# A change to a kernel

A Trainium2 kernel in raw Bass for eight cores. Each change is traced through the code before it is run; then its result is given, and at the end why.

## The inputs

From the reference program:

~~~python
D_MODEL = 1024
BATCH = 32
SEQ = 2048
DEPTH = 2
N_MIXERS = 2
N_MEM = 256
HG_HEADS = 8
HG_DK = D_MODEL // HG_HEADS
HG_DV = D_MODEL // HG_HEADS
D_MIX = HG_HEADS * HG_DV
HG_CHUNK = 16
CONV_WIDTH = 3
XA_HEADS = 4
XA_DH = 128
D_XA = XA_HEADS * XA_DH
D_IN = 4 * D_MIX + D_XA
D_CAT = D_MIX + D_XA
N_HGRN = (DEPTH + 1) // 2
N_CONV = DEPTH // 2
DN_ALPHA = (2 * DEPTH) ** 0.25
DN_BETA = (8 * DEPTH) ** -0.25
LN_EPS = 1e-5
RMS_EPS = 1e-5
kernel_name = "hgrn2_shortconv_memxattn_deepnorm_hybrid"
def setup_inputs(seed: int = 0) -> dict:
    key = jax.random.key(seed)
    ks = jax.random.split(key, 14)
    f32 = jnp.float32
    x = jax.random.normal(ks[0], (BATCH, SEQ, D_MODEL), f32)
    mem = jax.random.normal(ks[1], (BATCH, N_MEM, D_MODEL), f32)
    w_in = jax.random.normal(ks[2], (DEPTH, D_MODEL, D_IN), f32) * D_MODEL ** -0.5
    w_out = jax.random.normal(ks[3], (DEPTH, D_CAT, D_MODEL), f32) * (D_CAT ** -0.5 * DN_BETA)
    ln_g = 1.0 + 0.02 * jax.random.normal(ks[4], (DEPTH, D_MODEL), f32)
    ln_b = 0.02 * jax.random.normal(ks[5], (DEPTH, D_MODEL), f32)
    hgrn_lb_logits = 0.1 * jax.random.normal(ks[6], (N_HGRN + 1, D_MIX), f32)
    hgrn_norm_w = 1.0 + 0.02 * jax.random.normal(ks[7], (N_HGRN, HG_DV), f32)
    conv_w = jax.random.normal(ks[8], (N_CONV, CONV_WIDTH, D_MIX), f32) * CONV_WIDTH ** -0.5
    mem_ln_g = 1.0 + 0.02 * jax.random.normal(ks[9], (D_MODEL,), f32)
    mem_ln_b = 0.02 * jax.random.normal(ks[10], (D_MODEL,), f32)
    w_mem_kv = jax.random.normal(ks[11], (D_MODEL, 2 * D_XA), f32) * D_MODEL ** -0.5
    return {"x": x, "mem": mem, "w_in": w_in, "w_out": w_out, "ln_g": ln_g, "ln_b": ln_b,
            "hgrn_lb_logits": hgrn_lb_logits, "hgrn_norm_w": hgrn_norm_w, "conv_w": conv_w,
            "mem_ln_g": mem_ln_g, "mem_ln_b": mem_ln_b, "w_mem_kv": w_mem_kv}
~~~

## The kernel

This version passes the check below. Parts that the changes do not touch are left out, as marked.

~~~python
import numpy as np
from contextlib import ExitStack
import concourse.bass as bass
import concourse.mybir as mybir
from concourse.bass_utils import run_bass_kernel_spmd
F32 = mybir.dt.float32
BF16 = mybir.dt.bfloat16
AF = mybir.ActivationFunctionType
ALU = mybir.AluOpType
AX = mybir.AxisListType
D = 1024
DIN = 4608
# ... lines 13 to 20 left out
NRING = 12
NXR = 3
# ... lines 23 to 28 left out
class Queue:
    def __init__(self, eng):
        self.eng = eng
        self.met = {}
    def wait_ge(self, sem, value):
        if value > self.met.get(sem.name, 0):
            self.eng.wait_ge(sem, value)
            self.met[sem.name] = value
# ... lines 37 to 46 left out
SEMS = (
# ... lines 48 to 50 left out
    + ["cast_dve", "cast_act", "cast_pool"]
# ... lines 52 to 54 left out
    + ["lng0", "lng1", "lngm", "lbsub", "param", "lbl", "lbsig", "lbp", "ones", "cmask", "mhalf", "rmseps", "tmpf", "identf", "ident"]
    + ["lf", "en", "ed", "dgx", "scan", "rho", "dsub", "dgd", "carry", "ktb", "qtb", "k_tr", "ub", "state", "sq", "rs", "rg",
# ... lines 57 to 59 left out
class Kernel:
# ... lines 61 to 67 left out
    def sb(self, es, name, shape, dt):
        return es.enter_context(self.nc.sbuf_tensor(name, list(shape), dt))
    def ps(self, es, name, shape, dt):
        return es.enter_context(self.nc.psum_tensor(name, list(shape), dt))
    def schedule(self):
        nsb = self.nsb
        self.steps = 8 * nsb + 17
        self.mems, self.mem_at, self.tiles, self.tile_at, self.kv_at = [], {}, [], {}, {}
        for g in range(self.steps):
            i, s = divmod(g, 8)
            l, sb = (0, i) if s >= 4 else (1, i - 2)
            if 0 <= sb < nsb:
                self.mem_at[g] = len(self.mems)
                self.mems.append((g, l, sb, s % 4))
            l, sb, tt = (1, i - 3, 3) if s == 0 else (0, i - 1, s - 1) if s < 5 else (1, i - 2, s - 5)
            if 0 <= sb < nsb:
                self.tile_at[g] = len(self.tiles)
                self.tiles.append((g, l, sb, tt))
# ... lines 86 to 90 left out
        self.job_at = {g: j for j, (g, kind, n) in enumerate(self.jobs)}
        self.job_of = {(kind, n): j for j, (g, kind, n) in enumerate(self.jobs)}
        self.bf_no = {}
        for j, (g, kind, n) in enumerate(self.jobs):
            if kind == 0 or self.tiles[n][1] == 0:
                self.bf_no[j] = len(self.bf_no)
        for q in range(self.nseq):
            self.kv_at[8 * self.nsub * q - 2 if q else 3] = q
        self.parts = []
        for g in range(self.steps):
            self.parts += [(g, key) for key in self.parts_of(g)]
        self.first = {}
        for n, (g, key) in enumerate(self.parts):
# ... lines 104 to 107 left out
    def number_loads(self):
        self.part_value, self.back_value = {}, {}
        loads, backs = [0] * NRING, [0] * NRING
        for n, (g, key) in enumerate(self.parts):
# ... lines 112 to 118 left out
    def plan_staging(self):
        start = {}
        for n, (g, key) in enumerate(self.parts):
            start.setdefault(g, n)
        plan = []
        for key, n in self.first.items():
            g = self.parts[n][0]
            late = 0
            if n >= NRING:
                gp = self.parts[n - NRING][0]
                front = (gp in range(8 * self.nsb)) * 3 + (gp >= 1) + (gp in self.mem_at)
                late = int(gp == g - 1 and n - NRING - start[gp] >= front)
            plan.append((g - 1, late, 0, n, "part"))
        for i in range(12):
            plan.append((7 + i // 6, 1, 1, i, "wo0"))
            plan.append((16 + i // 3, 1, 1, i, "wo1"))
        plan.sort()
        first = [p for p in plan if p[0] < 0]
# ... lines 137 to 143 stand in the diff
        for f, (g, late, order, n, kind) in enumerate(plan):
# ... lines 145 to 154 stand in the diff
            uses[slot] += 1
            self.items.append((kind, n, eng, counts[eng], slot, 16 * uses[slot], last[slot]))
            last[slot] = f
            self.cast_at.setdefault((g, late), []).append(f)
        self.cast_total = counts
    def parts_of(self, g):
        keys = []
        u, ub, uc = self.head(g), self.head(g - 1), self.group(g)
        if u is not None:
            keys += [(0, u % 8, 1), (0, u % 8, 0)]
        if ub is not None:
            keys += [(0, ub % 8, 3)]
        if g in self.mem_at:
            _, l, sb, h = self.mems[self.mem_at[g]]
            keys += [(l, 8, h)]
        if u is not None:
# ... lines 171 to 174 left out
            keys += [(2, 0, i) for i in range(8)]
        return keys
    def head(self, g):
        return g if 0 <= g < 8 * self.nsb else None
    def group(self, g):
        return g - 13 if 0 <= g - 13 < 8 * self.nsb else None
    def cat_row(self, l, sb, r):
        if r < 3:
            return 15 * l + 2 * r + sb % 2, sb - 2
        return 15 * l + r + 3, sb - 1
def io_tensors(k):
    nc, nt = k.nc, k.nseq * k.slen
    k.x_d = nc.dram_tensor("x", [nt, D], F32, kind="ExternalInput").ap()
    k.mem_d = nc.dram_tensor("mem", [k.nseq * NMEM, D], F32, kind="ExternalInput").ap()
    k.win_d = nc.dram_tensor("w_in", [2, 9, 4, 128, 1024], F32, kind="ExternalInput").ap()
# ... lines 190 to 198 stand in the diff
    k.y_d = nc.dram_tensor("y", [nt, D], F32, kind="ExternalOutput").ap()
    k.winB = nc.dram_tensor("winB", [2, 9, 4, 128, 1024], BF16, kind="Internal").ap()
    k.woutB = nc.dram_tensor("woutB", [2, 4, 128, 3072], BF16, kind="Internal").ap()
    k.wkvB = nc.dram_tensor("wkvB", [8, 128, 1024], BF16, kind="Internal").ap()
    k.memn_d = nc.dram_tensor("memn", [k.nseq * NMEM, D], BF16, kind="Internal").ap()
    k.x1_d = nc.dram_tensor("x1", [nt, D], F32, kind="Internal").ap()
def tiles(k, es):
    k.ones = k.sb(es, "ones", [128, 128], BF16)
    k.cmask = k.sb(es, "cmask", [128, 128], F32)
    k.lng = [k.sb(es, f"lng{l}", [128, D], F32) for l in range(2)]
    k.lnb = [k.sb(es, f"lnb{l}", [128, D], F32) for l in range(2)]
    k.lbp = k.sb(es, "lbp", [128, 3, 8], F32)
    k.convw = k.sb(es, "convw", [128, 3, 8], F32)
    k.small = k.sb(es, "small", [128, 3], F32)
    k.normw, k.mhalf, k.rmseps = k.small[:, 0:1], k.small[:, 1:2], k.small[:, 2:3]
# ... lines 214 to 221 left out
    k.xr = [k.sb(es, f"xr{i}", [128, D], F32) for i in range(NXR)]
    k.xsb = [k.sb(es, f"xsb{i}", [128, D], BF16) for i in range(2)]
    k.xbb = [k.sb(es, f"xbb{i}", [128, D], BF16) for i in range(2)]
# ... lines 225 to 239 left out
    k.lbl = k.sg[:, 0:16].rearrange("p (r h) -> p r h", r=2)
# ... lines 241 to 258 left out
    k.bank["D"] = k.pS[:, 0, :]
# ... lines 260 to 262 left out
    k.stage = [k.perm[0][:], k.perm[1][:], k.KV[:, 1, :].bitcast(F32), k.memT[:].rearrange("p k t -> p (k t)").bitcast(F32),
# ... lines 264 to 272 left out
    g, kind, n = k.jobs[job]
    return k.tiles[n] if kind == 1 else None
def bf_gone(k, job):
    x = k.bf_no[job]
# ... lines 277 to 281 left out
def cast_target(k, kind, n, slot):
# ... lines 283 to 286 left out
    if kind == "wo0":
        return wo_piece(k, n)
    return k.stage[slot].bitcast(BF16)[:, 0:1024]
def wait_cast(k, q, f):
    kind, n, eng, value, slot, arrived, before = k.items[f]
# ... lines 292 to 300 left out
def tensor_program(k, pe):
    T, S, F = k.nc.tensor, k.sem, k.fills
# ... lines 303 to 308 left out
    def next_part(b, name):
        n = part_no[0]
        part_no[0] += 1
        k.part_fill.append((b, name))
        if n in k.item_of_part:
            kind, _, eng, value = k.items[k.item_of_part[n]][:4]
            pe.wait_ge(S["cast_" + eng], value)
# ... lines 316 to 324 left out
    def hgrn_scores(u):
        pe.wait_ge(S["ktb"], u + 1)
        pe.wait_ge(S["qtb"], u + 1)
        p = open_bank("D", ("sc", u))
# ... lines 329 to 339 left out
    def x_transpose(tt):
        b = "EFGH"[tt]
        p = open_bank(b, ("xt", tt)).bitcast(BF16).rearrange("p (k t) -> p k t", k=8)
        kind, _, eng, value = k.items[tt + (tt > 0)][:4]
        pe.wait_ge(S["cast_" + eng], value)
# ... lines 345 to 358 left out
    def hgrn_v(u, xT):
        w = next_part("A", ("v", u))
        p = open_bank("A", ("v", u))
# ... lines 362 to 365 left out
    def hgrn_o(u):
        p = open_bank("G", ("o", u))
        pe.wait_ge(S["drained_D"], F["sc", u])
        pe.wait_ge(S["ub"], u + 1)
# ... lines 370 to 377 left out
    def hgrn_ss(u):
        p = open_bank("F", ("ss", u))
        pe.wait_ge(S["sq"], u + 1)
        T.matmul(p, lhsT=k.ones[:], rhs=k.sqb[:], start=True, stop=True).then_inc(S["full_F"], 1)
    def mem_scores(m):
# ... lines 383 to 387 left out
        for half, b in enumerate("DE"):
            p = open_bank(b, ("s", m, half))
            for t in range(2):
                ts = slice((2 * half + t) * 128, (2 * half + t + 1) * 128)
# ... lines 392 to 399 left out
        for mc in range(2):
            mm = T.matmul(p, lhsT=mem_values(k, q)[:, mc, h * 128:(h + 1) * 128], rhs=PT[:, mc], start=(mc == 0), stop=(mc == 1))
        mm.then_inc(S["full_H"], 1)
    def out_half(n, half):
        g, l, sb, tt = k.tiles[n]
        b = "BC"[half]
        p = open_bank(b, ("y", l, sb, tt, half))
        pe.wait_ge(S["drained_H"], F["pv", k.mem_no[l, sb, 3]])
        if l == 0:
            pe.wait_ge(S["drained_G"], F["o", 8 * sb + 7])
        else:
            pe.wait_ge(S["cat1"], 8 * sb + 8)
        loads = sum(1 for i in range(1, n + 1) if k.tiles[i][1] != k.tiles[i - 1][1])
        for j in range(12):
            if j % 6 == 0:
# ... lines 415 to 421 stand in the diff
    def keys_values(q):
        pe.wait_ge(S["mem_tr"], 16 * (q + 1))
        for i in range(8):
            b = "HE"[i % 2]
            w = next_part(b, ("kv", q, i))
            p = open_bank(b, ("kv", q, i))
            if i < 4:
                for kc in range(8):
                    mm = T.matmul(p[:, 0:256], lhsT=w[:, kc, :], rhs=k.memT[:, kc, :], start=(kc == 0), stop=(kc == 7))
            else:
                for mc in range(2):
                    for kc in range(8):
                        mm = T.matmul(p[:, mc * 128:(mc + 1) * 128], lhsT=k.memT[:, kc, mc * 128:(mc + 1) * 128], rhs=w[:, kc, :], start=(kc == 0), stop=(kc == 7))
            mm.then_inc(S["full_" + b], 1)
    pe.wait_ge(S["ones"], 1)
# ... lines 437 to 441 left out
    for g in range(k.steps):
        u, ub, uc = k.head(g), k.head(g - 1), k.group(g)
        m, mb, n = k.mem_at.get(g), k.mem_at.get(g - 1), k.tile_at.get(g)
        if u is not None:
# ... lines 446 to 450 left out
            project("A", ("zf", u), xT)
            project("B", ("zq", u), xT)
        if ub is not None and ub < KEYS_PE:
            key_transpose(ub)
        if ub is not None:
            project("C", ("zg", ub), k.xTa[ub // 8 % 2])
            hgrn_scores(ub)
            hgrn_states(ub)
        if m is not None:
            l, sb = k.mems[m][1:3]
            if l == 1:
                for sem, value in rows_there(k, sb):
                    pe.wait_ge(sem, value)
            project("F", ("q", m), (k.xTa, k.xTb)[l][sb % 2])
        if u is not None:
            hgrn_v(u, xT)
        if n is not None:
            out_half(n, 0)
        if ub is not None:
            hgrn_o(ub)
        if m is not None:
# ... lines 472 to 478 stand in the diff
        if uc is not None:
            sb = uc // 8
# ... lines 481 to 486 stand in the diff
        if g in k.kv_at:
            keys_values(k.kv_at[g])
# ... lines 489 to 498 stand in the diff
        A.activation(out=k.thf[:], in_=bank["A"], func=AF.Tanh, scale=0.5).then_inc(S["drained_A"], 1)
    def query(u):
        act.wait_ge(S["qtb"], u)
        act.wait_ge(S["full_B"], F["zq", u])
        A.activation(out=k.qf[:], in_=bank["B"], func=AF.Silu).then_inc(S["drained_B"], 1)
    def gate(u):
        if u >= 1:
            act.wait_ge(S["drained_G"], F["o", u - 1])
        act.wait_ge(S["full_C"], F["zg", u])
        A.activation(out=k.gf[:], in_=bank["C"], func=AF.Silu).then_inc(S["drained_C"], 1)
    def log_forget(u):
        h = u % 8
        act.wait_ge(S["qtb"], u)
        act.wait_ge(S["drained_A"], F["zf", u])
        A.activation(out=k.lf[:], in_=k.thf[:], func=AF.Ln, scale=k.lbp[:, 0, h:h + 1], bias=k.lbp[:, 1, h:h + 1]).then_inc(S["lf"], 1)
    def values(u):
# ... lines 515 to 517 left out
        A.copy(out=k.vb[u % 2][:], in_=bank["A"]).then_inc(S["drained_A"], 1)
    def decays(u):
        act.wait_ge(S["ktb"], u)
        act.wait_ge(S["dsub"], u + 1)
        A.activation(out=k.En[:], in_=k.lf[:], func=AF.Exp, scale=-1.0).then_inc(S["en"], 1)
        act.wait_ge(S["en"], u + 1)
        A.activation(out=k.lf[:], in_=k.lf[:], func=AF.Exp).then_inc(S["ed"], 1)
        act.wait_ge(S["dgd"], u + 1)
        A.activation(out=k.dg[u % 2][:, 4:8], in_=k.dg[u % 2][:, 0:4], func=AF.Exp).then_inc(S["dgx"], 1)
    def squares(u):
# ... lines 528 to 530 left out
        A.activation(out=k.sqb[:], in_=bank["G"], func=AF.Square).then_inc(S["sq"], 1)
    def rms(u):
        act.wait_ge(S["rg"], u)
        act.wait_ge(S["full_F"], F["ss", u])
        A.activation(out=k.rs[:], in_=bank["F"], func=AF.Ln, scale=1.0 / 128.0, bias=k.rmseps).then_inc(S["drained_F"], 1)
        act.wait_ge(S["drained_F"], F["ss", u])
        A.activation(out=k.rs[:], in_=k.rs[:], func=AF.Exp, scale=-0.5).then_inc(S["rs"], 1)
    def mem_query(m):
# ... lines 539 to 541 left out
        A.activation(out=k.qx[:], in_=bank["F"], func=AF.Copy, scale=XA_SCALE).then_inc(S["drained_F"], 1)
    def mem_exp(m):
# ... lines 544 to 546 left out
        for t in range(4):
            b = "DE"[t // 2]
            e = A.activation(out=k.P[:, t, :], in_=bank[b][:, t % 2 * 256:(t % 2 + 1) * 256], func=AF.Exp, bias=k.nmax[:, t:t + 1], accum_out=k.xsum[:, t:t + 1])
            if t % 2 == 1:
                e.then_inc(S["drained_" + b], 1)
    def mem_row(m):
# ... lines 553 to 557 left out
        A.copy(out=out, in_=bank["H"]).then_inc(S["drained_H"], 1)
    def conv_b(uc):
# ... lines 560 to 562 left out
        A.copy(out=k.bcp[:], in_=bank["A"]).then_inc(S["drained_A"], 1)
    def conv_tap2(uc):
# ... lines 565 to 567 left out
        A.activation(out=k.cv[:], in_=k.ubuf[:, 2:ST + 2], func=AF.Copy, scale=k.convw[:, 2, c:c + 1]).then_inc(S["cv0"], 1)
    def conv_gate(uc):
        act.wait_ge(S["cat1"], uc)
        act.wait_ge(S["full_C"], F["zs", uc])
        A.activation(out=k.sg[:], in_=bank["C"], func=AF.Silu).then_inc(S["drained_C"], 1)
    def bf_rows(job):
        x = k.bf_no[job]
        if x >= 2:
            act.wait_ge(S[f"bf_gone{x % 2}"], 16 * (x // 2))
        act.wait_ge(S["lnout"], job + 1)
        A.copy(out=k.xbb[x % 2][:], in_=k.xr[job % NXR][:]).then_inc(S["xbb"], 1)
    def keys_values(q):
        if q == 1:
            act.wait_ge(S["cast_pool"], k.cast_total["pool"])
# ... lines 582 to 586 left out
        for i in range(8):
            b = "HE"[i % 2]
            act.wait_ge(S["full_" + b], F["kv", q, i])
            if i < 4:
                A.copy(out=mem_keys(k, q, i), in_=bank[b][:, 0:256]).then_inc(S["drained_" + b], 1)
            else:
                h = i - 4
                A.copy(out=mem_values(k, q)[:, :, h * 128:(h + 1) * 128], in_=bank[b][:, 0:256].rearrange("p (m j) -> p m j", m=2)).then_inc(S["drained_" + b], 1)
    def casts(g, late):
        for f in k.cast_at.get((g, late), ()):
            kind, n, eng, value, slot = k.items[f][:5]
            if eng == "act":
                wait_cast(k, act, f)
                A.copy(out=cast_target(k, kind, n, slot), in_=k.stage[slot]).then_inc(S["cast_act"], 1)
    def x_columns(tt):
        b = "EFGH"[tt]
        act.wait_ge(S["full_" + b], F["xt", tt])
        A.copy(out=k.xTa[0][:, :, tt * 128:(tt + 1) * 128], in_=bank[b].bitcast(BF16).rearrange("p (k t) -> p k t", k=8)).then_inc(S["drained_" + b], 1)
    casts(-1, 0)
    x_columns(1)
    x_columns(3)
    act.wait_ge(S["lbsub"], 1)
    A.activation(out=k.lbp[:, 2, :], in_=k.lbp[:, 2, :], func=AF.Tanh, scale=0.5).then_inc(S["lbsig"], 1)
    act.wait_ge(S["lbp"], 3)
    act.wait_ge(S["rmseps"], 1)
# ... lines 612 to 618 stand in the diff
        if ub is not None:
            gate(ub)
        if u is not None or ub is not None or m is not None:
# ... lines 622 to 633 stand in the diff
            mem_exp(m)
        if ub is not None:
            rms(ub)
        if mb is not None:
# ... lines 638 to 645 stand in the diff
            A.preload_act_table_set(TABLE_SILU)
        if uc is not None:
# ... lines 648 to 654 stand in the diff
    onesb = k.ones[:, 0:1].to_broadcast([128, ST])
    def mask_scores(u):
        if u >= 1:
            dve.wait_ge(S["full_G"], F["o", u - 1])
        dve.wait_ge(S["full_D"], F["sc", u])
        V.tensor_tensor(out=k.Ab[:].rearrange("p (c t) -> p c t", c=4), in0=bank["D"].rearrange("p (c t) -> p c t", c=4),
                        in1=k.cmask[:].unsqueeze(1).to_broadcast([128, 4, 128]), op=ALU.mult).then_inc(S["drained_D"], 1)
    def states(u):
        h, dg, W = u % 8, k.dg[u % 2], k.W[u % 8]
        fresh = u // 8 % k.nsub == 0
        dve.wait_ge(S["dgx"], u + 1)
        if u >= 1:
            dve.wait_ge(S["full_G"], F["o", u - 1])
        if u >= 8:
            dve.wait_ge(S["drained_E"], F["ds", u - 8])
        for c in range(4):
# ... lines 671 to 678 left out
            if c == 3:
                ops.then_inc(S["ub"], 1)
            dve.wait_ge(S["full_E"], F["ds", u])
            V.scalar_tensor_tensor(out=W[:], in0=W[:], scalar=dg[:, 4 + c:5 + c], in1=bank["E"][:, cs], op0=ALU.mult, op1=ALU.add).then_inc(S["state" if c < 3 else "drained_E"], 1)
    def scan(u):
# ... lines 684 to 687 left out
        V.tensor_tensor_scan(out=k.Bt[:], data0=onesb, data1=k.lf[:], initial=0.0, op0=ALU.mult, op1=ALU.add).then_inc(S["scan"], 1)
# ... lines 689 to 696 left out
    def keys(u):
# ... lines 698 to 705 left out
        V.scalar_tensor_tensor(out=k.ktb[:], in0=k.thf[:], scalar=-1.0, in1=k.En[:], op0=ALU.add, op1=ALU.mult).then_inc(S["ktb"], 1)
# ... lines 707 to 721 left out
    def residual(job, half):
        g, l, sb, tt = tile_of(k, job)
        b, xr = "BC"[half], k.xr[job % NXR]
        hs = slice(half * 512, (half + 1) * 512)
        dve.wait_ge(S[f"res_in{job % NXR}"], 16 * (job // NXR + 1))
        dve.wait_ge(S["full_" + b], F["y", l, sb, tt, half])
        V.scalar_tensor_tensor(out=xr[:, hs], in0=xr[:, hs], scalar=ALPHA, in1=bank[b], op0=ALU.mult, op1=ALU.add).then_inc(S["drained_" + b], 1)
    def ln_stats(job, half):
# ... lines 730 to 732 left out
        else:
            g, l, sb, tt = t
            b = "BC"[half]
            dve.wait_ge(S["drained_" + b], F["y", l, sb, tt, half])
        V.bn_stats(out=k.lnst[job % 2][:, half, :], in_=k.xr[job % NXR][:, half * 512:(half + 1) * 512]).then_inc(S["lnst"], 1)
# ... lines 738 to 744 left out
    def ln_center(job):
# ... lines 746 to 749 left out
        V.tensor_scalar(out=mv[:, 1:2], in0=mv[:, 1:2], scalar1=LN_EPS, scalar2=None, op0=ALU.add).then_inc(S["lneps"], 1)
        gam = ln_params(job)[0]
        V.scalar_tensor_tensor(out=xr[:], in0=xr[:], scalar=mv[:, 0:1], in1=gam[:], op0=ALU.subtract, op1=ALU.mult).then_inc(S["lnc"], 1)
    def ln_out(job):
# ... lines 754 to 757 left out
        V.scalar_tensor_tensor(out=xr[:], in0=xr[:], scalar=mv[:, 2:3], in1=bet[:], op0=ALU.mult, op1=ALU.add).then_inc(S["lnout"], 1)
    def hgrn_out(u):
# ... lines 760 to 764 left out
        V.scalar_tensor_tensor(out=out, in0=bank["G"], scalar=k.normw, in1=k.gf[:], op0=ALU.mult, op1=ALU.mult).then_inc(S["drained_G"], 1)
# ... lines 766 to 772 left out
    def conv_taps(uc):
# ... lines 774 to 776 left out
        V.scalar_tensor_tensor(out=k.cv[:], in0=k.ubuf[:, 1:ST + 1], scalar=k.convw[:, 1, c:c + 1], in1=k.cv[:], op0=ALU.mult, op1=ALU.add).then_inc(S["cv1"], 1)
        dve.wait_ge(S["cv1"], uc + 1)
        V.scalar_tensor_tensor(out=k.cv[:], in0=k.ubuf[:, 0:ST], scalar=k.convw[:, 0, c:c + 1], in1=k.cv[:], op0=ALU.mult, op1=ALU.add).then_inc(S["cv2"], 1)
    def conv_out(uc):
# ... lines 781 to 783 left out
        V.tensor_tensor(out=k.sg[:], in0=bank["D"], in1=k.sg[:], op=ALU.mult).then_inc(S["drained_D"], 1)
# ... lines 785 to 789 left out
    def casts(g, late):
        for f in k.cast_at.get((g, late), ()):
            kind, n, eng, value, slot = k.items[f][:5]
            if eng == "dve":
                wait_cast(k, dve, f)
                V.tensor_copy(cast_target(k, kind, n, slot), k.stage[slot]).then_inc(S["cast_dve"], 1)
# ... lines 796 to 804 left out
    casts(-1, 0)
    x_columns(0)
    x_columns(2)
    dve.wait_ge(S["lbl"], 16)
    V.tensor_tensor(out=k.lbp[:, 2, :], in0=k.lbl[:, 0, :], in1=k.lbl[:, 1, :], op=ALU.subtract).then_inc(S["lbsub"], 1)
    dve.wait_ge(S["lbsig"], 1)
    V.tensor_scalar(out=k.lbp[:, 0, :], in0=k.lbp[:, 2, :], scalar1=-0.25, scalar2=0.25, op0=ALU.mult, op1=ALU.add).then_inc(S["lbp"], 1)
    dve.wait_ge(S["lbp"], 1)
    V.tensor_scalar(out=k.lbp[:, 1, :], in0=k.lbp[:, 0, :], scalar1=-1.0, scalar2=1.0, op0=ALU.mult, op1=ALU.add).then_inc(S["lbp"], 1)
    V.tensor_scalar(out=k.lbp[:, 2, :], in0=k.lbp[:, 0, :], scalar1=-1.0, scalar2=None, op0=ALU.mult).then_inc(S["lbp"], 1)
    dve.wait_ge(S["lbp"], 3)
    dve.wait_ge(S["ones"], 1)
    dve.wait_ge(S["cmask"], 1)
    dve.wait_ge(S["param"], 32)
    for g in range(k.steps):
        u, ub, uc = k.head(g), k.head(g - 1), k.group(g)
        m, job = k.mem_at.get(g), k.job_at.get(g)
        tile = job is not None and tile_of(k, job) is not None
        if ub is not None and ub < KEYS_PE:
            key_columns(ub)
        if ub is not None:
            mask_scores(ub)
            states(ub)
# ... lines 828 to 834 stand in the diff
            residual(job, 0)
        if job is not None:
            ln_stats(job, 0)
        if tile:
            residual(job, 1)
        if job is not None:
            ln_stats(job, 1)
        if m is not None:
            mem_recip(m)
        if job is not None:
            ln_center(job)
            ln_out(job)
        if ub is not None:
            hgrn_out(ub)
        if uc is not None:
# ... lines 850 to 856 stand in the diff
        n = 4 * (sb - 1) + tt
        if n < 2:
            b = "EFGH"[tt]
            pool.wait_ge(S["full_" + b], F["xt", tt])
        pool.wait_ge(S[f"x_tr{tt % 2}"], 16 * (n // 2))
        P.dma_start(out=k.xsb[tt % 2][:], in_=k.x_d[sb * ST + tt * 128:sb * ST + (tt + 1) * 128, :]).then_inc(S[f"x_in{tt % 2}"], 16)
    def halo_in(uc):
        pool.wait_ge(S["cv2"], uc)
        if uc // 8 % k.nsub == 0:
            P.memset(k.ubuf[:, 0:2], 0.0).then_inc(S["halo_in"], 1)
        else:
            pool.wait_ge(S["halo_out"], uc - 7)
            P.tensor_copy(k.ubuf[:, 0:2], k.halo[:, uc % 8, :]).then_inc(S["halo_in"], 1)
    def halo_out(uc):
        pool.wait_ge(S["drained_B"], F["zc", uc])
# ... lines 872 to 875 left out
        P.tensor_tensor(out=mv[:, 2:3], in0=mv[:, 1:2], in1=k.mhalf, op=ALU.pow).then_inc(S["lnrstd"], 1)
    def rms_gate(u):
        pool.wait_ge(S["drained_C"], F["zg", u])
        pool.wait_ge(S["rs"], u + 1)
        P.tensor_tensor(out=k.gf[:], in0=k.gf[:], in1=k.rs[:], op=ALU.mult).then_inc(S["rg"], 1)
    def mem_norm(m):
        pool.wait_ge(S["xrec"], m + 1)
        for t in range(4):
            e = P.tensor_scalar(out=k.P[:, t, :], in0=k.P[:, t, :], scalar1=k.xrec[:, t:t + 1], scalar2=1.0, op0=ALU.mult, op1=ALU.mult)
        e.then_inc(S["pn"], 1)
    def store(job):
        t = tile_of(k, job)
        if t is None:
            return
        g, l, sb, tt = t
# ... lines 891 to 898 stand in the diff
                P.tensor_copy(cast_target(k, kind, n, slot), k.stage[slot]).then_inc(S["cast_pool"], 1)
    P.memset(k.tmpf, 1.0).then_inc(S["tmpf"], 1)
    pool.wait_ge(S["tmpf"], 1)
    P.affine_select(out=k.cv[:, 0:128], in_=k.tmpf, pattern=[[-1, 128]], compare_op=ALU.is_equal, fill=0.0, base=0, channel_multiplier=1).then_inc(S["identf"], 1)
    pool.wait_ge(S["identf"], 1)
    P.tensor_copy(k.ident[:], k.cv[:, 0:128]).then_inc(S["ident"], 1)
    P.affine_select(out=k.cmask[:], in_=k.tmpf, pattern=[[1, 128]], compare_op=ALU.is_ge, fill=0.0, base=0, channel_multiplier=-1).then_inc(S["cmask"], 1)
    P.memset(k.rmseps, RMS_EPS).then_inc(S["rmseps"], 1)
    P.memset(k.mhalf, -0.5).then_inc(S["mhalf"], 1)
# ... lines 908 to 916 stand in the diff
            halo_in(uc)
        if job is not None:
            rstd(job)
        if ub is not None:
            rms_gate(ub)
        if m is not None:
            mem_norm(m)
        if job is not None:
# ... lines 925 to 931 stand in the diff
def sync_program(k, sp):
    Y, S, F = k.nc.sync, k.sem, k.fills
    def load_part(n):
        if n >= len(k.parts) or n in k.item_of_part:
            return
        l, c, a = key = k.parts[n][1]
        first = k.first[key]
        b, name = k.part_fill[n - NRING]
        sp.wait_ge(S["full_" + b], F[name])
        if n - NRING in k.back_value:
            sp.wait_ge(S[f"back{n % NRING}"], k.back_value[n - NRING])
        sp.wait_ge(S[f"back{first % NRING}"], k.back_value[first])
        src = k.wkvB[a, :, :] if l == 2 else k.winB[l, c, a, :, :]
# ... lines 945 to 950 stand in the diff
            if before is not None and before not in handled:
                return
            if before is not None and k.items[before][0] == "wo1":
                sp.wait_ge(S[f"st_back{slot}"], 16 * (1 + sum(1 for i in k.items[:before] if i[0] == "wo1" and i[4] == slot)))
            if slot == 3 and before is None:
                if 0 not in passes:
                    return
                sp.wait_ge(S["full_H"], F["kv", 0, 6])
                sp.wait_ge(S["full_E"], F["kv", 0, 7])
            if kind == "x":
                src = k.x_d[n * 128:(n + 1) * 128, :]
            elif kind == "part":
                l, c, a = k.parts[n][1]
                src = k.wkv_d[a, :, :] if l == 2 else k.win_d[l, c, a, :, :]
            else:
                src = k.wout_d[0 if kind == "wo0" else 1, n // 3, :, n % 3 * 1024:(n % 3 + 1) * 1024]
            Y.dma_start(out=k.stage[slot], in_=src).then_inc(S[f"st_in{slot}"], 16)
            staged[0] += 1
    def write_back(g, late):
        for f in k.cast_at.get((g, late), ()):
            kind, n, eng, value, slot = k.items[f][:5]
            sp.wait_ge(S["cast_" + eng], value)
            if kind == "part":
                l, c, a = k.parts[n][1]
                dst = k.wkvB[a, :, :] if l == 2 else k.winB[l, c, a, :, :]
# ... lines 976 to 982 stand in the diff
        g, pl, sb, tt = k.tiles[after]
        sp.wait_ge(S["full_" + b], F["y", pl, sb, tt, q // 2])
        sp.wait_ge(S[f"wo_back{q}"], 16)
        if l == 1:
            for slot in range(4):
                sp.wait_ge(S[f"st_back{slot}"], 16 * sum(1 for i in k.items if i[0] == "wo1" and i[4] == slot))
        Y.dma_start(out=k.wo[q][:].rearrange("p k j -> p (k j)"), in_=k.woutB[l, q, :, :]).then_inc(S[f"wo{q}"], 16)
    def x_transpose(sb, tt):
        n = 4 * (sb - 1) + tt
        if sb >= 2:
            sp.wait_ge(S["full_F"], F["q", k.mem_no[0, sb - 2, 3]])
            sp.wait_ge(S["full_C"], F["zg", 8 * (sb - 2) + 7])
        sp.wait_ge(S[f"x_in{tt % 2}"], 16 * (n // 2 + 1))
        Y.dma_start_transpose(out=k.xTa[sb % 2][:, :, tt * 128:(tt + 1) * 128], in_=k.xsb[tt % 2][:]).then_inc(S[f"x_tr{tt % 2}"], 16)
    def key_transpose(u):
        if u >= 1:
            sp.wait_ge(S["full_E"], F["ds", u - 1])
        sp.wait_ge(S["ktb"], u + 1)
        if u == KEYS_PE:
            sp.wait_ge(S["drained_H"], F["kt", u - 1])
        Y.dma_start_transpose(out=k.ktok[:], in_=k.ktb[:]).then_inc(S["k_tr"], 16)
    def p_transpose(m):
        if m >= 1:
            sp.wait_ge(S["full_H"], F["pv", m - 1])
        sp.wait_ge(S["pn"], m + 1)
        Y.dma_start_transpose(out=k.PT[:], in_=k.P[:].rearrange("p t j -> p (t j)")).then_inc(S["p_tr"], 16)
    def load_rows(job):
        t = tile_of(k, job)
        if job >= NXR:
            before = job - NXR
            bt = tile_of(k, before)
            if before in k.bf_no:
                sp.wait_ge(S["xbb"], k.bf_no[before] + 1)
            if bt is not None:
                sp.wait_ge(S[f"res_out{before % NXR}"], 16 * stores_before(k, before))
# ... lines 1018 to 1020 left out
        else:
            g, l, sb, tt = t
            if l == 1:
                done = k.job_of[1, k.tile_no[0, sb, tt]]
                sp.wait_ge(S[f"res_out{done % NXR}"], 16 * stores_before(k, done))
            src = (k.x_d, k.x1_d)[l][sb * ST + tt * 128:sb * ST + (tt + 1) * 128, :]
        Y.dma_start(out=k.xr[job % NXR][:], in_=src).then_inc(S[f"res_in{job % NXR}"], 16)
    def rows_away(job):
        x = k.bf_no[job]
        t = tile_of(k, job)
        sp.wait_ge(S["xbb"], x + 1)
        if t is None:
            i = k.jobs[job][2]
            Y.dma_start(out=k.memn_d[i * 128:(i + 1) * 128, :], in_=k.xbb[x % 2][:]).then_inc(S[f"bf_gone{x % 2}"], 16)
            return
        g, l, sb, tt = t
        if sb >= 2:
            last = 8 * (sb - 2) + 7
            sp.wait_ge(S["full_D"], F["za", last])
            sp.wait_ge(S["full_F"], F["q", k.mem_no[1, sb - 2, 3]])
        Y.dma_start_transpose(out=k.xTb[sb % 2][:, :, tt * 128:(tt + 1) * 128], in_=k.xbb[x % 2][:]).then_inc(S[f"bf_gone{x % 2}"], 16)
    def mem_transpose(q):
        if q >= 1:
            sp.wait_ge(S["full_H"], F["kv", q - 1, 6])
            sp.wait_ge(S["full_E"], F["kv", q - 1, 7])
        for i in range(2):
            sp.wait_ge(*bf_gone(k, k.job_of[0, 2 * q + i]))
        Y.dma_start_transpose(out=k.memT[:], in_=k.memn_d[q * NMEM:(q + 1) * NMEM, :]).then_inc(S["mem_tr"], 16)
    passes = set()
    stage()
    load_rows(0)
    Y.dma_start(out=k.lng[1][:], in_=k.mg_d[0:1, :].partition_broadcast(128)).then_inc(S["lngm"], 16)
    Y.dma_start(out=k.lnb[1][:], in_=k.mb_d[0:1, :].partition_broadcast(128)).then_inc(S["lngm"], 16)
    write_back(-1, 0)
    reloaded = [NRING]
    last_mem = MEM_STEPS[2 * k.nseq - 1]
    def loads(count):
        for _ in range(count):
            load_part(reloaded[0])
# ... lines 1060 to 1066 stand in the diff
        loads((m is not None) + (u is not None))
# ... lines 1068 to 1074 stand in the diff
            for q in range(2, 4):
                load_wo(k.tiles[n + 1][1], q, n)
        if g + 1 in k.job_at:
            load_rows(k.job_at[g + 1])
        loads(2 * (uc is not None))
        if m is not None:
            p_transpose(m)
        loads(2 * (uc is not None))
# ... lines 1083 to 1097 stand in the diff
            sp.wait_ge(S["lnout"], k.job_at[last_mem] + 1)
            Y.dma_start(out=k.lng[1][:], in_=k.lng_d[1:2, :].partition_broadcast(128)).then_inc(S["lng1"], 16)
            Y.dma_start(out=k.lnb[1][:], in_=k.lnb_d[1:2, :].partition_broadcast(128)).then_inc(S["lng1"], 16)
def build(nseq, slen):
    nc = bass.Bass("TRN2", target_bir_lowering=False)
    with ExitStack() as es:
        k = Kernel(nc, es, nseq, slen)
        pe, act, dve, pool, sp = (Queue(e) for e in (nc.tensor, nc.scalar, nc.vector, nc.gpsimd, nc.sync))
        io_tensors(k)
        tiles(k, es)
        tensor_program(k, pe)
        scalar_program(k, act)
        vector_program(k, dve)
        pool_program(k, pool)
        sync_program(k, sp)
    return nc
_NC_CACHE = {}
def _layout_w_in(w):
    wk = w.reshape(2, 8, 128, DIN)
    mix = wk[..., :4096].reshape(2, 8, 128, 4, 8, 128)
    mix = mix.transpose(0, 4, 3, 2, 1, 5)
    xa = wk[..., 4096:].reshape(2, 8, 128, 4, 128).transpose(0, 3, 2, 1, 4)[:, None]
    out = np.concatenate([mix, xa], axis=1)
    return np.ascontiguousarray(out.reshape(2, 9, 4, 128, 1024))
def _layout_w_out(w):
    wk = w.reshape(2, 12, 128, 2, 512)[:, list(ROWS)]
    wk = wk.reshape(2, 2, 6, 128, 2, 512).transpose(0, 4, 1, 3, 2, 5)
    return np.ascontiguousarray(wk.reshape(2, 4, 128, 3072))
def _layout_w_kv(w):
    wk = w.reshape(8, 128, 8, 128).transpose(2, 1, 0, 3)
    return np.ascontiguousarray(wk.reshape(8, 128, 1024))
def kernel(**inputs):
    x = np.ascontiguousarray(np.asarray(inputs["x"], dtype=np.float32))
    mem = np.ascontiguousarray(np.asarray(inputs["mem"], dtype=np.float32))
    Bt, S, _ = x.shape
    nseq = Bt // NCORES
    key = (nseq, S)
    if key not in _NC_CACHE:
        _NC_CACHE[key] = build(nseq, S)
    nc = _NC_CACHE[key]
    shared = {
        "w_in": _layout_w_in(np.asarray(inputs["w_in"], dtype=np.float32)),
# ... lines 1140 to 1148 stand in the diff
    }
    in_maps = []
    for c in range(NCORES):
        m = dict(shared)
        m["x"] = x[c * nseq:(c + 1) * nseq].reshape(nseq * S, D)
        m["mem"] = mem[c * nseq:(c + 1) * nseq].reshape(nseq * NMEM, D)
        in_maps.append(m)
    res = run_bass_kernel_spmd(nc, in_maps, core_ids=list(range(NCORES)))
    out = np.concatenate([r["y"].reshape(nseq, S, D) for r in res.results], axis=0)
    return out.astype(np.float32)
~~~

## The check

Each version is built for the chip and then run in the instruction-level simulator with its race detector on. The run must end, and the outputs must be finite and agree with the reference within bounds. A version can fail by a data race, a semaphore race, a deadlock, NaN or inf, wrong values, a read of memory that it has not written, or a refusal by the build. The simulator fills memory that was never written with NaN and refuses most reads of bytes that still belong to an earlier tile.

## Change 1, to the kernel above

~~~diff
--- before.py
+++ after.py
@@ -137,7 +137,7 @@
         rest = [p for p in plan if p[0] >= 0]
         xs = [(-1, 0, 0, tt, "x") for tt in range(4)]
         plan = [xs[0], first[0]] + xs[1:] + first[1:] + rest
-        self.items, self.cast_at, self.item_of_part = [], {}, {}
+        self.items, self.cast_at, self.item_of_part, self.item_of_wo = [], {}, {}, {}
         counts = {"dve": 0, "act": 0, "pool": 0}
         last = [None] * NSTAGE
         uses = [0] * NSTAGE
@@ -145,10 +145,11 @@
             if kind == "x":
                 eng = "act" if n % 2 else "dve"
             elif kind == "part":
-                eng = "act" if self.parts[n][1][0] == 1 or f % 2 else "dve"
+                eng = "pool"
                 self.item_of_part[n] = f
             else:
                 eng = "pool"
+                self.item_of_wo[kind, n] = f
             counts[eng] += 1
             slots = (0, 1, 2, 4, 5, 6, 7) if g < 7 else (0, 1, 2, 3, 6, 7) if g < 16 else (0, 1, 2, 3)
             slot = min(slots, key=lambda i: -1 if last[i] is None else last[i])
@@ -190,9 +191,9 @@
     k.wout_d = nc.dram_tensor("w_out", [2, 4, 128, 3072], F32, kind="ExternalInput").ap()
     k.lng_d = nc.dram_tensor("ln_g", [2, D], F32, kind="ExternalInput").ap()
     k.lnb_d = nc.dram_tensor("ln_b", [2, D], F32, kind="ExternalInput").ap()
-    k.lbl_d = nc.dram_tensor("hgrn_lb_logits", [2, D], F32, kind="ExternalInput").ap()
-    k.nw_d = nc.dram_tensor("hgrn_norm_w", [1, 128], F32, kind="ExternalInput").ap()
-    k.cw_d = nc.dram_tensor("conv_w", [1, 3, D], F32, kind="ExternalInput").ap()
+    k.lbl_d = nc.dram_tensor("hgrn_lb_logits", [128, 2, 8], F32, kind="ExternalInput").ap()
+    k.nw_d = nc.dram_tensor("hgrn_norm_w", [128, 1], F32, kind="ExternalInput").ap()
+    k.cw_d = nc.dram_tensor("conv_w", [128, 3, 8], F32, kind="ExternalInput").ap()
     k.mg_d = nc.dram_tensor("mem_ln_g", [1, D], F32, kind="ExternalInput").ap()
     k.mb_d = nc.dram_tensor("mem_ln_b", [1, D], F32, kind="ExternalInput").ap()
     k.wkv_d = nc.dram_tensor("w_mem_kv", [8, 128, 1024], F32, kind="ExternalInput").ap()
@@ -415,7 +416,7 @@
                 if loads:
                     pe.wait_ge(S[f"wo{2 * half + j // 6}"], 16 * loads)
                 else:
-                    pe.wait_ge(S["cast_pool"], 6 * half + 3 * (j // 6) + 3)
+                    pe.wait_ge(S["cast_pool"], k.items[k.item_of_wo["wo0", 6 * half + 3 * (j // 6) + 2]][3])
             row = k.cat_row(l, sb, ROWS[j])[0]
             mm = T.matmul(p, lhsT=k.cat[:, row, tt * 128:(tt + 1) * 128], rhs=k.wo[2 * half + j // 6][:, j % 6, :], start=(j == 0), stop=(j == 11))
         mm.then_inc(S["full_" + b], 1)
@@ -472,7 +473,8 @@
             mem_scores(m)
         if n is not None:
             out_half(n, 1)
-        if ub is not None:
+        late = n is None and uc is not None
+        if ub is not None and not late:
             hgrn_ss(ub)
         if mb is not None:
             mem_read(mb)
@@ -481,6 +483,8 @@
             for sem, value in rows_there(k, sb):
                 pe.wait_ge(sem, value)
             project("A", ("zb", uc), k.xTb[sb % 2])
+            if ub is not None and late:
+                hgrn_ss(ub)
             project("B", ("zc", uc), k.xTb[sb % 2])
             project("C", ("zs", uc), k.xTb[sb % 2])
             project("D", ("za", uc), k.xTb[sb % 2])
@@ -489,10 +493,10 @@
 def scalar_program(k, act):
     A, S, F = k.nc.scalar, k.sem, k.fills
     bank = k.bank
-    with k.nc.allow_non_contiguous_dma(reason="tiny param gathers"):
-        A.dma_start(out=k.lbl, in_=k.lbl_d.rearrange("r (h p) -> p r h", p=128)).then_inc(S["lbl"], 16)
-        A.dma_start(out=k.convw[:], in_=k.cw_d[0].rearrange("w (c p) -> p w c", p=128)).then_inc(S["param"], 16)
-        A.dma_start(out=k.normw, in_=k.nw_d.rearrange("o p -> p o")).then_inc(S["param"], 16)
+    A.dma_start(out=k.lbl, in_=k.lbl_d[:, :, :]).then_inc(S["lbl"], 16)
+    A.dma_start(out=k.convw[:], in_=k.cw_d[:, :, :]).then_inc(S["param"], 16)
+    with k.nc.allow_non_contiguous_dma(reason="one value for each partition"):
+        A.dma_start(out=k.normw, in_=k.nw_d[:, :]).then_inc(S["param"], 16)
     def forget(u):
         act.wait_ge(S["ktb"], u)
         act.wait_ge(S["full_A"], F["zf", u])
@@ -612,7 +616,7 @@
     act.wait_ge(S["param"], 32)
     for g in range(k.steps):
         u, ub, uc = k.head(g), k.head(g - 1), k.group(g)
-        m, mb, job = k.mem_at.get(g), k.mem_at.get(g - 1), k.job_at.get(g)
+        m, mb, before = k.mem_at.get(g), k.mem_at.get(g - 1), k.job_at.get(g - 1)
         if u is not None:
             forget(u)
             query(u)
@@ -622,12 +626,13 @@
             A.preload_act_table_set(TABLE_LOG)
         if u is not None:
             log_forget(u)
+        if before in k.bf_no:
+            bf_rows(before)
         if m is not None:
             mem_query(m)
         if u is not None:
             values(u)
             decays(u)
-        casts(g, 0)
         if ub is not None:
             squares(ub)
         if m is not None:
@@ -638,8 +643,6 @@
             mem_row(mb)
         if uc is not None:
             conv_b(uc)
-        if job in k.bf_no:
-            bf_rows(job)
         if uc is not None:
             conv_tap2(uc)
         if uc is not None or k.head(g + 1) is not None:
@@ -648,7 +651,6 @@
             conv_gate(uc)
         if g in k.kv_at:
             keys_values(k.kv_at[g])
-        casts(g, 1)
 def vector_program(k, dve):
     V, S, F = k.nc.vector, k.sem, k.fills
     bank = k.bank
@@ -828,7 +830,6 @@
         if u is not None:
             scan(u)
             keys(u)
-        casts(g, 0)
         if m is not None:
             mem_max(m)
         if tile:
@@ -850,7 +851,6 @@
             conv_product(uc)
             conv_taps(uc)
             conv_out(uc)
-        casts(g, 1)
 def pool_program(k, pool):
     P, S, F = k.nc.gpsimd, k.sem, k.fills
     def load_x(sb, tt):
@@ -891,8 +891,8 @@
         pool.wait_ge(S["lnout"], job + 1)
         dst = (k.x1_d, k.y_d)[l]
         P.dma_start(out=dst[sb * ST + tt * 128:sb * ST + (tt + 1) * 128, :], in_=k.xr[job % NXR][:]).then_inc(S[f"res_out{job % NXR}"], 16)
-    def casts(g):
-        for f in k.cast_at.get((g, 1), ()):
+    def casts(g, late):
+        for f in k.cast_at.get((g, late), ()):
             kind, n, eng, value, slot = k.items[f][:5]
             if eng == "pool":
                 wait_cast(k, pool, f)
@@ -908,9 +908,12 @@
     P.memset(k.rho[:], 0.0)
     P.tensor_copy(k.ones[:], k.tmpf).then_inc(S["ones"], 1)
     pool.wait_ge(S["mhalf"], 1)
+    casts(-1, 0)
     for g in range(k.steps):
         u, ub, uc = k.head(g), k.head(g - 1), k.group(g)
         m, job = k.mem_at.get(g), k.job_at.get(g)
+        if g < 12:
+            casts(g, 0)
         if u is not None and 1 <= u % 8 <= 4 and u // 8 + 1 < k.nsb:
             load_x(u // 8 + 1, u % 8 - 1)
         if uc is not None:
@@ -925,7 +928,9 @@
             store(job)
         if uc is not None:
             halo_out(uc)
-        casts(g)
+        if g >= 12:
+            casts(g, 0)
+        casts(g, 1)
     for i in range(NXR):
         last = max(j for j in range(len(k.jobs)) if j % NXR == i)
         pool.wait_ge(S[f"res_out{i}"], 16 * stores_before(k, last))
@@ -945,6 +950,7 @@
         Y.dma_start(out=k.ring[n % NRING][:].rearrange("p k j -> p (k j)"), in_=src).then_inc(S[f"part{n % NRING}"], 16)
     staged = [0]
     handled = set()
+    recent = []
     def stage():
         while staged[0] < len(k.items):
             kind, n, eng, value, slot, arrived, before = k.items[staged[0]]
@@ -976,7 +982,11 @@
                 Y.dma_start(out=dst, in_=k.ring[n % NRING][:].rearrange("p k j -> p (k j)")).then_inc(S[f"back{n % NRING}"], 16)
             if kind == "wo1":
                 Y.dma_start(out=k.woutB[1, n // 3, :, n % 3 * 1024:(n % 3 + 1) * 1024], in_=k.stage[slot].bitcast(BF16)[:, 0:1024]).then_inc(S[f"st_back{slot}"], 16)
-            handled.add(f)
+            recent.append(f)
+            for r in list(recent):
+                if k.items[r][0] != "wo1" or len(recent) > 3:
+                    recent.remove(r)
+                    handled.add(r)
             stage()
     def load_wo(l, q, after):
         b = "BC"[q // 2]
@@ -1060,7 +1070,9 @@
             reloaded[0] += 1
     for g in range(k.steps):
         u, ub, uc = k.head(g), k.head(g - 1), k.group(g)
-        m, n, job = k.mem_at.get(g), k.tile_at.get(g), k.job_at.get(g)
+        m, n, before = k.mem_at.get(g), k.tile_at.get(g), k.job_at.get(g - 1)
+        if g < 12:
+            write_back(g, 0)
         loads(2 * (u is not None) + (ub is not None))
         if u is not None and 2 <= u % 8 <= 5 and u // 8 + 1 < k.nsb:
             x_transpose(u // 8 + 1, u % 8 - 2)
@@ -1068,7 +1080,10 @@
         if n is not None and n + 1 < len(k.tiles) and k.tiles[n + 1][1] != k.tiles[n][1]:
             for q in range(2):
                 load_wo(k.tiles[n + 1][1], q, n)
-        write_back(g, 0)
+        if g >= 12:
+            write_back(g, 0)
+        if before in k.bf_no:
+            rows_away(before)
         if u is not None and u >= KEYS_PE:
             key_transpose(u)
         if n is not None and n + 1 < len(k.tiles) and k.tiles[n + 1][1] != k.tiles[n][1]:
@@ -1083,15 +1098,13 @@
         if g in k.kv_at:
             loads(8)
             passes.add(k.kv_at[g])
-        if job in k.bf_no:
-            rows_away(job)
         if g + 1 in k.kv_at:
             mem_transpose(k.kv_at[g + 1])
         if g == 1:
             Y.dma_start(out=k.lng[0][:], in_=k.lng_d[0:1, :].partition_broadcast(128)).then_inc(S["lng0"], 16)
             Y.dma_start(out=k.lnb[0][:], in_=k.lnb_d[0:1, :].partition_broadcast(128)).then_inc(S["lng0"], 16)
         if 12 <= g < 16:
-            sp.wait_ge(S["cast_pool"], 3 * (g - 12) + 3)
+            sp.wait_ge(S["cast_pool"], k.items[k.item_of_wo["wo0", 3 * (g - 12) + 2]][3])
             Y.dma_start(out=k.woutB[0, g - 12, :, :], in_=k.wo[g - 12][:].rearrange("p k j -> p (k j)")).then_inc(S[f"wo_back{g - 12}"], 16)
         write_back(g, 1)
         if g == last_mem + 1:
@@ -1140,9 +1153,9 @@
         "w_out": _layout_w_out(np.asarray(inputs["w_out"], dtype=np.float32)),
         "ln_g": np.ascontiguousarray(np.asarray(inputs["ln_g"], dtype=np.float32)),
         "ln_b": np.ascontiguousarray(np.asarray(inputs["ln_b"], dtype=np.float32)),
-        "hgrn_lb_logits": np.ascontiguousarray(np.asarray(inputs["hgrn_lb_logits"], dtype=np.float32)),
-        "hgrn_norm_w": np.ascontiguousarray(np.asarray(inputs["hgrn_norm_w"], dtype=np.float32)),
-        "conv_w": np.ascontiguousarray(np.asarray(inputs["conv_w"], dtype=np.float32)),
+        "hgrn_lb_logits": np.ascontiguousarray(np.asarray(inputs["hgrn_lb_logits"], dtype=np.float32).reshape(2, 8, 128).transpose(2, 0, 1)),
+        "hgrn_norm_w": np.ascontiguousarray(np.asarray(inputs["hgrn_norm_w"], dtype=np.float32).reshape(128, 1)),
+        "conv_w": np.ascontiguousarray(np.asarray(inputs["conv_w"], dtype=np.float32).reshape(3, 8, 128).transpose(2, 0, 1)),
         "mem_ln_g": np.ascontiguousarray(np.asarray(inputs["mem_ln_g"], dtype=np.float32)).reshape(1, D),
         "mem_ln_b": np.ascontiguousarray(np.asarray(inputs["mem_ln_b"], dtype=np.float32)).reshape(1, D),
         "w_mem_kv": _layout_w_kv(np.asarray(inputs["w_mem_kv"], dtype=np.float32)),
~~~

### Trace

1. Hunks, in the diff's order.
- `plan_staging`: `item_of_wo` is added, and every "part" cast gets `eng = "pool"` (`cast_pool` counts change).
- `io_tensors` and `kernel()`: three parameter tensors are laid out on the host.
- `out_half`: the `cast_pool` value comes from the item table.
- `tensor_program`: `hgrn_ss` moves behind `project("A", ("zb", uc))` when `late` (banks F, A).
- `scalar_program`: parameter DMAs; `bf_rows` moves to the following step (`before`, `xbb`); the step casts go.
- `vector_program`: the step casts go.
- `pool_program`: `casts(g, late)`; `casts(g, 0)` runs at the top for g < 12 and after `halo_out` for g >= 12.
- `sync_program`: `recent` delays `handled`; `write_back(g, 0)` is placed by g; `rows_away` moves to the following step; the `wo0` wait value comes from the table.

2. Parameters. `reshape(2, 8, 128).transpose(2, 0, 1)` gives [p, r, h], which is what `"r (h p) -> p r h"` read. `conv_w` becomes [p, w, c] in the same way and `normw` is [128, 1]. Shapes match `k.lbl` (2 by 8), `k.convw` [128, 3, 8] and `k.normw`. The semaphores `lbl` 16 and `param` 32 are unchanged. Values agree.

3. Cast on Pool. The source is an F32 stage slot and the target a BF16 ring slot, both SBUF, through `P.tensor_copy`, a legal GpSimd copy. The tensor queue's `next_part` reads `eng` and `value` from the item, so it follows to `cast_pool`. The x items stay on `act` and `dve`, whose `casts(-1, 0)` calls remain; Pool gains its own `casts(-1, 0)`.

4. `wo0` values. Pool counts now include parts, so the constant `6 * half + ...` would be wrong; `k.items[...][3]` takes the recorded count of the third piece of that quarter. It is consistent in both places.

5. Moved `bf_rows` and `rows_away`. For layer 0, `tile_at` uses `(0, i - 1, s - 1)`, so tiles tt = 0..3 of sb 0 sit at g = 9, 10, 11, 12. Their rows used to be sent off in the same step. Now `rows_away` of the g = 12 tile is called by the sync queue in step 13.
The first reader in the groups is uc = g - 13 = 0, at g = 13: the tensor queue waits `rows_there(k, sb)` and then runs `project("A", ("zb", uc), k.xTb[sb % 2])`. The body of `rows_there` is left out; the projection covers ST = 512 columns, so it needs all four transposed tiles, the last included. Question: can the sync queue reach `rows_away` in step 13 without the tensor queue getting past that point?

6. Sync order in step 13: `loads(...)`, `x_transpose`, `loads((m is not None) + (u is not None))`, then
`if g >= 12: write_back(g, 0)`, and only after it
`if before in k.bf_no: rows_away(before)`.
The loads wait for fills such as zf and zq of the step, both issued by the tensor queue ahead of zb, so they pass. `write_back(13, 0)` waits `cast_pool` for each item in `cast_at[(13, 0)]`.

7. Is `cast_at[(13, 0)]` empty? Parts first used at g = 14 are planned at (13, late). Group uc = 1 first runs at 14 and takes four layer-1 parts (zb, zc, zs, za); the key lines are partly left out, but four `project` calls consume four parts.
Step 13 has u = 13, ub = 12, m (s = 5, layer 0, sb 1), v and uc = 0: 2 + 1 + 1 + 1 + 4 = 9 parts. Step 14 likewise, with its group parts at offsets 5..8. Subtracting NRING = 12, n - 12 falls at offsets 5 + 9 - 12 = 2, then 3, 4, 5 of step 13. `front` is 3 + 1 + 1 = 5, so `late` is 0, 0, 0, 1. Three items stand in (13, 0), and all three are Pool casts now.

8. Pool order in step 13: `halo_in(0)`, `rstd` if a job exists, `rms_gate(12)`, `mem_norm`, `store` if a job exists, `halo_out(0)`, then `casts(13, 0)`. So the casts come behind these two waits, among others:
- `halo_out(0)`: `pool.wait_ge(S["drained_B"], F["zc", uc])` with uc = 0.
- `rms_gate(12)`: `pool.wait_ge(S["rs"], u + 1)`, that is 13.

9. What meets them? The zc fill is issued after zb, which sits behind `rows_there`. Bank B has no tile fill in step 13, because s = 5 gives layer 1, sb = -1, so n is None; the zc count is its own fill and cannot be met by another.
For `rs`, the same n = None with uc = 0 makes `late` true, so `hgrn_ss(12)` runs after the zb projection. The scalar queue's `rms(12)` waits `full_F` of that fill, so `rs` does not reach 13 either.

10. Closing the ring. Sync `write_back(13, 0)` waits on Pool `casts(13, 0)`; Pool stands at `rms_gate(12)`; that needs `rs`, hence `hgrn_ss(12)`; the tensor queue stands at `rows_there` of sb 0; that needs the `bf_gone` increment of the g = 12 tile, which only sync's `rows_away` issues, later on the same queue. Queues run their waits in program order, as the Trainium skill's overview page describes each engine as one instruction stream with its own program counter, so nothing steps round it.
Could Pool have cast these items earlier? `casts` at the top is guarded by `if g < 12`; for 13 it is not taken.

11. Does the run get as far as 13? For g < 12 Pool casts first and waits on front fills of the same step or on fills of earlier steps, which no Pool work of that step feeds on the printed lines. In step 12 there is no uc (12 - 13 < 0), so `late` is false, `hgrn_ss` keeps its place and `casts(12, 0)` is reached. One unsettled place: `mem_transpose(0)` in step 2 needs both first memory jobs sent off; `MEM_STEPS` is left out. A job at step 2 would hang there instead, with the same kind of failure.

12. `recent` holds back only `wo1` items from `handled` until more than three are recent; these start at g = 16, beyond the stop.

13. Weighing. The value and layout changes hold. The ring in step 13 does not depend on timing: each of its links is a program-order position or a wait that only the next link meets. Its one hidden link is `rows_there`; if that omitted the last tile there would be a race instead, yet its use as the guard of `xTb` makes the wait the plain reading. The forecast is a hang at step 13.

Verdict before the run: it deadlocks (chance of passing: 4 in 100).

### Result

The version deadlocked.

~~~text
DeadlockException: Deadlock detected!
simulate(): machine quiescent with 5 timeline(s) still parked — deadlock:
  Core 0: ACT waits for PE, PE waits for SP, SP waits for PL, PL waits for ACT.
  Core 0: ACT is stuck at I-23830 (EventSemaphore, just before kernel.py:539): full_F (Sem105) is 19 and must be >= 20. PE I-1697 (Matmult, kernel.py:382) would add 1, but comes 12 instructions after I-1685, where PE is stuck; 237 more instructions would add to it.
  Core 0: PE is stuck at I-1685 (EventSemaphore, just before kernel.py:324): bf_gone1 (Sem172) is 48 and must be >= 64. SP I-42047 (DmaTransposeAnt, kernel.py:1051) would add 16, but comes 10 instructions after I-42037, where SP is stuck; 32 more instructions would add to it.
  Core 0: SP is stuck at I-42037 (EventSemaphore, just before kernel.py:982): cast_pool (Sem158) is 60 and must be >= 61. PL I-39413 (TensorCopy, kernel.py:899) would add 1, but comes 11 instructions after I-39402, where PL is stuck; 43 more instructions would add to it.
  Core 0: PL is stuck at I-39402 (EventSemaphore, just before kernel.py:880): rs (Sem210) is 12 and must be >= 13. ACT I-23833 (Activation, kernel.py:541) would add 1, but comes 3 instructions after I-23830, where ACT is stuck; 115 more instructions would add to it.
  Core 0: DVE is stuck at I-30298 (EventSemaphore, just before kernel.py:767): rg (Sem211) is 12 and must be >= 13. PL I-39403 (TensorTensor, kernel.py:880) would add 1, but comes 1 instruction after I-39402, where PL is stuck; 115 more instructions would add to it.
~~~

## Trying a fix

Steps 8 to 10 of the trace found this ring: `full_F` 19 of 20, `bf_gone1` 48 of 64, `cast_pool` 60 of 61, `rs` 12 of 13. `rows_away` must precede `write_back(g, 0)`. `recent` would also withhold a `wo1` slot that the third part of (17, 0) needs.

~~~diff
--- before.py
+++ after.py
@@ -985,5 +985,5 @@
             recent.append(f)
             for r in list(recent):
-                if k.items[r][0] != "wo1" or len(recent) > 3:
+                if k.items[r][0] != "wo1" or f - r >= 3:
                     recent.remove(r)
                     handled.add(r)
@@ -1081,8 +1081,8 @@
             for q in range(2):
                 load_wo(k.tiles[n + 1][1], q, n)
+        if before in k.bf_no:
+            rows_away(before)
         if g >= 12:
             write_back(g, 0)
-        if before in k.bf_no:
-            rows_away(before)
         if u is not None and u >= KEYS_PE:
             key_transpose(u)
~~~

`rows_away` needs only `xbb`, reached from front fills and the previous step's `lnout`, so the tensor queue passes `rows_there`. With four slots, item f + 1 reuses the slot of f - 3; releasing by distance frees it even when parts stand between `wo1` items. The remaining risk is a hidden ring after step 13, in left-out waits or in the memory jobs before `mem_transpose`. The printed waits of steps 14 to 21 show none, so a pass is likely. Chance of passing: 80 in 100.

The patched version passed the check.

The pass confirms that issuing `rows_away(before)` ahead of `write_back(g, 0)` opens the ring, though the patched version was not run on a chip. It cures the fault and keeps the casts on Pool and the later `bf_rows`. It gives up issuing the write-backs before `rows_away(before)`. The `f - r >= 3` hunk was not tested alone, so no run shows its need or the old form's failure. The try's statement that `rows_away` needs only `xbb` holds in step 13, for the tiles of sb 0 and 1 and for the memory jobs. From sb 2 on it also waits for `full_D` of a za fill and `full_F` of a q fill, both issued in earlier steps.

## Why change 1 failed

The deciding rule comes from the code and the message: a queue does not pass its own unmet wait. Before the change, two things protected these lines: `rows_away(job)` ran in the tile's own step, and part casts sat on DVE or ACT. `hgrn_ss` also preceded zb, but that order alone would not have opened the ring, because `halo_out(0)`, ahead of the cast on Pool, waits for `drained_B` of zc, which is issued after zb. A chip would hang likewise (not run).

The second rule is for the stage slots: the write-back of item f must release the slot that item f + 1 reuses. From step 16 on four slots are used in turn, so that is the slot of f - 3. The old test counted the entries left in `recent`, and parts drop out of it at once. By the code, two `wo1` items then stay withheld while parts go by. No run tested this alone.

The trace in hindsight. The forecast of a deadlock in step 13 was right. Steps 6 to 10 decided it: they name all four links, and the message shows the same ones. The recount in step 7 holds: offsets 2, 3, 4, 5 against a front of 5 give `late` 0, 0, 0, 1.

Steps 5 and 10 rested on the left-out body of `rows_there`, and step 7 partly on left-out keys; the `bf_gone1` wait settles the first, and the `cast_pool` wait agrees with the second. Step 11's doubt over `mem_transpose(0)` is settled, since the run reached step 13.

Step 12 passed over the `recent` bookkeeping as lying beyond the stop. It runs while the kernel is built, but the transfers that it delays come later, so the failing run says nothing about them. The patched version replaces the test, and its pass does not show whether the old form would fail.

To carry over. When casts move to another engine and a transfer moves to the next step, list each queue's waits in that step in program order, and check that no queue waits for work which itself needs an instruction later on the same queue. When a slot's release is delayed, check that it still comes before the next item that needs the slot.
